# A change to a kernel

A Trainium2 kernel in raw Bass. Each change is traced through the code before it is run; then its result is given, and at the end why.

## The inputs

From the reference program:

~~~python
D_MODEL = 1024
BATCH = 1
SEQ = 1024
DEPTH = 1
DEC_BATCH = 8
DEC_SEQ = 4
PAST_LEN = 1024
PAGE_SIZE = 128
N_HEADS = 8
HEAD_DIM = 64
N_KV_HEADS = 2
GROUP = N_HEADS // N_KV_HEADS
NSA_WIDTH = N_HEADS * HEAD_DIM
KV_WIDTH = N_KV_HEADS * HEAD_DIM
CMP_LEN = 32
CMP_STRIDE = 16
CMP_HIDDEN = 128
SLC_BLK = 64
TOP_N = 16
WINDOW = 512
Q_BLOCK = 128
ROPE_THETA = 10000.0
ATTN_SCALE = HEAD_DIM ** -0.5
FORCE_BONUS = 1e4
NEG_INF = -1e30
GMLP_WIDTH = 512
GMLP_GROUPS = 8
GMLP_GROUP_DIM = GMLP_WIDTH // GMLP_GROUPS
GMLP_CHUNK = 128
N_MEM = 256
CROSS_HEADS = 4
CROSS_HEAD_DIM = D_MODEL // CROSS_HEADS
CROSS_SCALE = CROSS_HEAD_DIM ** -0.5
D_FF = -(-8 * D_MODEL // (3 * 256)) * 256
NORM_EPS = 1e-6
IN_SIZES = (NSA_WIDTH, KV_WIDTH, KV_WIDTH, KV_WIDTH, KV_WIDTH, KV_WIDTH, KV_WIDTH, N_HEADS * 3,
            GMLP_WIDTH, GMLP_WIDTH, D_MODEL, D_MODEL)
IN_WIDTH = sum(IN_SIZES)
IN_SPLITS = tuple(sum(IN_SIZES[:i + 1]) for i in range(len(IN_SIZES) - 1))
~~~

The reference program's inputs, by name, type and shape:

~~~text
x_prompt: float32 [1, 1024, 1024]
x_sample: float32 [8, 4, 1024]
mem_prompt: float32 [1, 256, 1024]
cache_cmp_k: float32 [1, 80, 128, 2, 64]
cache_cmp_v: float32 [1, 80, 128, 2, 64]
cache_slc_k: float32 [1, 80, 128, 2, 64]
cache_slc_v: float32 [1, 80, 128, 2, 64]
page_table: int32 [8, 8]
state_win_k: float32 [1, 8, 512, 2, 64]
state_win_v: float32 [1, 8, 512, 2, 64]
cache_mem_k: float32 [1, 8, 256, 4, 256]
cache_mem_v: float32 [1, 8, 256, 4, 256]
g_mix: float32 [1, 1024]
w_in: float32 [1, 1024, 4376]
cmp_pe: float32 [1, 2, 32, 64]
cmp_w1: float32 [1, 2, 32, 64, 128]
cmp_w2: float32 [1, 2, 128, 64]
gmlp_ln_g: float32 [1, 512]
gmlp_ln_b: float32 [1, 512]
gmlp_ws: float32 [1, 8, 128, 128]
gmlp_bs: float32 [1, 8, 128]
w_branch_a: float32 [1, 512, 1024]
w_branch_b: float32 [1, 512, 1024]
w_out: float32 [1, 1024, 1024]
g_cross: float32 [1, 1024]
g_mem: float32 [1, 1024]
w_cq: float32 [1, 1024, 1024]
w_ck: float32 [1, 1024, 1024]
w_cv: float32 [1, 1024, 1024]
w_co: float32 [1, 1024, 1024]
g_ffn: float32 [1, 1024]
w_gate: float32 [1, 1024, 2816]
w_up: float32 [1, 1024, 2816]
w_down: float32 [1, 2816, 1024]
g_final: float32 [1024]
~~~

## The kernel

This version passes the check below. Parts that the changes do not touch are left out, as marked.

~~~python
from contextlib import ExitStack, nullcontext
import numpy as np
import concourse.bass as bass
from concourse import mybir
ALU = mybir.AluOpType
ACT = mybir.ActivationFunctionType
F32 = mybir.dt.float32
F32R = mybir.dt.float32r
I32 = mybir.dt.int32
X = mybir.AxisListType.X
P = 128
D = 1024
KD = D // P
NP = 1024
NB = 8
NS = 4
TS = NB * NS
T = NP + TS
NT = NP // P
CH = 3
C = T // CH
HD = 64
G = 4
CMP = 63
SRC = NB + 1
PAIRS = 512
PAGES = 8
N_POOL = 80
WIN = 512
NM = 256
# ... lines 31 to 33 left out
NEG = -1e30
# ... lines 35 to 49 left out
    causal = np.concatenate([np.zeros((P, NP - P), np.float32), diag], axis=1)
# ... lines 51 to 85 left out
class Chain:
    def __init__(self, eng, sem):
        self.eng, self.sem, self.n = eng, sem, 0
    def __call__(self, ins):
        self.n += 1
        ins.then_inc(self.sem, 1)
        self.eng.wait_ge(self.sem, self.n)
class SplitStream:
    def __init__(self, sb, sem, ctx, name, depth, sets, rounds_on_act=False, loads=2, later=False, raw=None):
        self.sets, self.rounds_on_act, self.loads = sets, rounds_on_act, loads
        self.raw = sb(ctx, f"{name}_raw", [P, 2, depth, P]) if raw is None else raw
        self.w_hi, self.w_lo = [None, None], [None, None]
        if not later:
            self.place_halves(sb, ctx, name, depth)
        self.w_in = [sem(f"{name}_w{s}") for s in range(2)]
        self.rounded, self.split, self.passed, self.done, self.freed = (
            sem(f"{name}_{x}") for x in ("rounded", "split", "passed", "done", "freed"))
    def load_tile(self, sp, it, step, m, copies):
        sp.wait_ge(self.split, step * it + (m + 1))
        for dst, src in copies:
# ... lines 106 to 140 left out
        last = first + tiles - 2
# ... lines 142 to 175 left out
    def multiply(self, pe, first, tiles, groups, ready=None):
# ... lines 177 to 179 left out
    def place_halves(self, sb, ctx, name, depth, slots=(0, 1)):
# ... lines 181 to 188 left out
    def take_tile(self, eng, it, step, m, use, n=0):
# ... lines 190 to 204 left out
def products(ps, hi, lo, depth=KD):
    return lambda b, c: [(ps[b][:, 0:C], 0, [(hi[:, k, cols(c)], lo[:, k, cols(c)]) for k in range(depth)])]
def flat(x):
    return x.rearrange("p a t -> p (a t)")
# ... lines 209 to 213 left out
    at = b * PAGES + q * half
# ... lines 215 to 227 left out
BOTH = 2 * CMP
# ... lines 229 to 231 left out
    def __init__(self, sem):
        self.table_in, self.rows_in, self.scaled, self.turned, self.kept = (sem(f"mem_{x}") for x in ("table", "rows", "scaled", "turned", "kept"))
        self.squared, self.rooted, self.inverted = (sem(f"mem_{x}") for x in ("squared", "rooted", "inverted"))
        self.done, self.key_kept, self.full, self.row_kept, self.stored = (sem(f"mem_{x}") for x in ("done", "key_kept", "full", "row_kept", "stored"))
        self.key_w_in, self.w_in = [sem(f"mem_key_w{n}") for n in range(4)], [sem(f"mem_w{h}") for h in range(2)]
    def place(self, spare):
        self.normed, self.rows, self.keys = (flat(spare[:, n:n + 2, :])[:, 0:2 * D] for n in (0, 4, 6))
        self.normed, self.keys = (x.rearrange("p (k c) -> p k c", k=KD) for x in (self.normed, self.keys))
# ... lines 240 to 255 left out
    def __init__(self, sem, sb, ctx):
        self.ws, self.tril = sb(ctx, "ws", [P, 8, P]), sb(ctx, "tril", [P, P])
        self.lane, self.bias = sb(ctx, "lane", [TS, 8, TS]), sb(ctx, "bias", [P, 4, P])
        self.ln_g, self.ln_b = sb(ctx, "ln_g", [P, 512]), sb(ctx, "ln_b", [P, 512])
        self.loaded, self.ws_in = sem("gm_loaded"), sem("gm_ws_in")
# ... lines 261 to 270 left out
    def __init__(self, sem, sb, ctx, mem):
        self.mem = mem
        self.home = sb(ctx, "hid", [P, 2 * 2 * SRC * CMP])
        self.kv = self.home[:, 0:12 * P].rearrange("p (s n c) -> p s n c", s=2, n=6)
        self.gv = self.home[0:TS, 12 * P:12 * P + 512]
        self.kv_out, self.gv_out = [sem(f"kv_out{s}") for s in range(2)], sem("gv_out")
        self.count = [0, 0]
# ... lines 278 to 284 left out
    def __init__(self, nc, sem, ctx):
        self.causal, self.hidden = (ctx.enter_context(nc.sbuf_tensor(name, shape, F32, side="right"))
                                    for name, shape in (("causal", [P, NP]), ("hidden", [P, NT, CMP])))
        self.loaded = sem("mask_in")
# ... lines 289 to 295 left out
    def __init__(self, sem, name, src, hi, lo, gain=None):
        self.src, self.hi, self.lo, self.gain = src, hi, lo, gain
        self.rounded, self.split = sem(f"{name}_x_rounded"), sem(f"{name}_x_split")
# ... lines 299 to 314 left out
    def __init__(self, sem, name, xT, hi, lo, gain, ones, eps, scratch, sq):
        super().__init__(sem, name, [xT[:, k] for k in range(KD)], hi, lo, gain)
        self.xT, self.ones, self.eps = xT, ones, eps
        self.part, self.root = (scratch[:, C * CH * a:C * CH * (a + 1)].rearrange("p (k t) -> p k t", t=C) for a in range(2))
        self.sq = sq
        self.cleared, self.squares, self.spread, self.rooted, self.ready = (
            sem(f"{name}_{x}") for x in ("cleared", "squares", "spread", "rooted", "ready"))
# ... lines 322 to 348 left out
    at = slice(n * P, (n + 1) * P)
# ... lines 350 to 355 left out
def build(nc, i, o):
    with ExitStack() as top, nc.allow_non_contiguous_dma(reason="small tables"):
        taken = []
        def sem(name):
            taken.append(nc.alloc_semaphore(name))
            return taken[-1]
# ... lines 362 to 365 left out
        def sb(ctx, name, shape, dt=F32):
            return ctx.enter_context(nc.sbuf_tensor(name, shape, dt))
        def sb_right(ctx, name, shape, dt=F32):
            return ctx.enter_context(nc.sbuf_tensor(name, shape, dt, side="right"))
        def banks(ctx, n):
            return [ctx.enter_context(nc.psum_tensor(f"bank{k}_{nc.next_id()}", [P, 512], F32)) for k in range(n)]
        ident = sb(top, "ident", [P, P])
# ... lines 373 to 381 left out
        with ExitStack() as mid:
            qk = sb(mid, "qk", [P, 10, T])
            wide = mid.enter_context(ExitStack())
            tail = mid.enter_context(ExitStack())
            with ExitStack() as mix:
                uv = sb(mix, "uv", [P, 8, T])
                with ExitStack() as early:
                    mem = Memory(sem)
                    with ExitStack() as first:
                        gr = first.enter_context(nc.sbuf_tensor("gr", [P, T], F32, side="right"))
                        xT = first.enter_context(nc.sbuf_tensor("x_first", [P, KD, T], F32, side="right"))
                        with ExitStack() as parts:
                            hi, lo = halved(parts, "mix")
                            mem.place(xT)
                            project(nc, i, sem, sb, banks, xT, x_kept, hi, lo, qk, uv, gr, gate_kept, ident, ones, eps, gains, G_MIX, mem)
                        vtok = sb(mix, "vtok", [P, NT, 2, P])
                        gates = sb(mix, "gates", [P, NT + 1, 24])
                        ck = sb(mix, "ck", [P, SRC, CMP])
                        cv = sb(mix, "cv", [CMP, SRC, P])
                        table = sb(mix, "table", [1, NB * PAGES], I32)
                        both = sb(mix, "ck_both", [P, BOTH]), sb(mix, "cv_both", [P, P])
                        w1 = sb(early, "w1", [P, 2, 16, P])
                        pe_in = sb(early, "pe_in", [P, 2, 16])
                        mem.w = sb(early, "mem_w", [P, 2, KD, 512])
                        key_pages = [mem.w[:, b // 4].rearrange("p k c -> p (k c)").rearrange("p (b j c) -> p b j c", b=4, j=4)[:, b % 4] for b in range(NB)]
                        page_in = [[[sem(f"page_in{k}_{b}_{q}") for q in range(2)] for b in range(NB)] for k in range(2)]
                        rows_out = RowStores(sem, sb, early, mem)
                        with ExitStack() as parts:
                            tables = RowTables(sem, sb, parts)
                            rope(nc, i, sem, sb, banks, qk, ident, eps, gains[:, G_MEM], mem, tables, rows_out.home[:])
# ... lines 412 to 425 stand in the diff
                        attend_sample(nc, i, o, sem, sb, banks, qk, uv, vtok, gates, ck, cv, oT, ident, table, keys, key_in, st, both)
                    clear_semaphores()
# ... lines 428 to 430 left out
                    merge(nc, i, sem, sb, banks, st, oT, uv, qk, hi, lo, gate_kept, to_out)
            xT = sb(mid, "xT", [P, KD, T])
            with ExitStack() as held:
# ... lines 434 to 436 left out
                with ExitStack() as parts:
                    late = LateNorm(sem, "cq", xT, hi, lo, gains[:, G_CROSS], ones, eps, flat(qk[:, 8:10, :]), sb(parts, "cq_sq", [P, C])[:])
# ... lines 439 to 464 left out
        ps = banks(ctx, 6)
        tp = banks(ctx, 2)
# ... lines 467 to 480 left out
        x_stored, sigmoid_done, chain = sem("x_stored"), sem("sigmoid_done"), sem("mix_chain")
# ... lines 482 to 695 left out
        done, sin_done, cos_done = sem("roped"), sem("rope_sin"), sem("rope_cos")
# ... lines 697 to 765 left out
def rows_and_gmlp(nc, i, o, sem, sb, banks, gT, qk, uv, vtok, gates, ident, table, w1, pe_in, mem, mk_kept, tables, rows_out, key_pages, page_in):
    with ExitStack() as ctx:
        ws, tril, lane, bias, ln_g, ln_b, loaded, ws_in = (
            tables.ws, tables.tril, tables.lane, tables.bias, tables.ln_g, tables.ln_b, tables.loaded, tables.ws_in)
# ... lines 770 to 782 left out
        copied, v_kept, v_rooted, var_ready, chain, vn_ready, s_used = (
            sem(f"rw_{x}") for x in ("copied", "v_kept", "rooted", "var", "chain", "vn", "s_used"))
        gates_done, gv_copied = sem("gates_done"), sem("gv_copied")
        cmp_in = sem("cmp_in")
        after = []
# ... lines 788 to 794 left out
        with nc.Block() as block:
# ... lines 796 to 932 left out
            def _(dve):
# ... lines 934 to 960 left out
                def spatial(t):
# ... lines 962 to 964 left out
                    if t < NT:
                        dve.tensor_tensor(sp_t[:, s], y, bias[:], ALU.add).then_inc(s_used, 1)
                    else:
                        dve.tensor_tensor(sp_t[:, s, :, 0:TS].rearrange("p a (b i) -> p a b i", b=NB),
                                          y[:, :, 0:TS].rearrange("p a (b i) -> p a b i", b=NB),
                                          bias[:, :, 0:NS].unsqueeze(2).to_broadcast([P, 4, NB, NS]), ALU.add).then_inc(s_used, 1)
                    dve.wait_ge(s_used, t + 1)
                    dve.tensor_tensor(uv[:, 0:4, at(t)], sp_t[:, s, :, 0:r], uv[:, 0:4, at(t)], ALU.mult)
                dve.wait_ge(loaded, 16 * 5)
                dve.wait_ge(lane_full, 1)
                dve.tensor_tensor(wlane[:].rearrange("p g (b i) -> p g b i", b=NB),
                                  mem_ps[1][0:TS, 0:8 * NS].rearrange("p (g i) -> p g i", g=8).unsqueeze(2).to_broadcast([TS, 8, NB, NS]),
                                  lane[:].rearrange("p g (b i) -> p g b i", b=NB), ALU.mult).then_inc(lane_kept, 1)
                layer_norm(0)
                for t in range(NT + 1):
# ... lines 980 to 986 stand in the diff
        hid = rows_out.home[:].rearrange("p (k h n) -> p k h n", k=2, h=2)
        first_pairs = sb(ctx, "pairs", [P, 2, 5, 8, PAIRS // 8])
        pairs = [flat(uv[:, 4:8, :])[:, 0:2 * 4 * PAIRS].rearrange("p (h b j c) -> p h b j c", h=2, b=4, j=8), first_pairs[:]]
        value_pages = sb(ctx, "pages", [P, NB, 4, 2 * P])
        pages = [key_pages, [value_pages[:, b] for b in range(NB)]]
        ps = banks(ctx, 8)
        turned = [sem(f"pair_turned{a}") for a in range(2)]
# ... lines 994 to 1000 stand in the diff
            return range(b0, min(b1, NB))
        first_turn = [0]
# ... lines 1003 to 1009 left out
        with nc.Block() as block:
# ... lines 1011 to 1013 left out
            def _(sp):
# ... lines 1015 to 1017 left out
                rows_out.wait_memory(sp)
# ... lines 1019 to 1022 left out
            def _(pool):
                for b in range(4, NB):
                    gather(pool, mybir.EngineType.Pool, 0, b, 1)
                rows_out.wait_memory(pool)
                for b in range(NB):
                    gather(pool, mybir.EngineType.Pool, 1, b, 1)
                pool.memset(cv_both[:], 0.0)
                pool.memset(ck_both[:], 0.0).then_inc(cleared, 1)
# ... lines 1031 to 1037 stand in the diff
                    k = CMP_STEPS[s][0]
                    b, q = paged(s)[n], first_turn[s] + n
                    for half in range(2):
                        pe.wait_ge(page_in[k][b][half], 8 * PAGES)
# ... lines 1042 to 1047 left out
                def output(s):
# ... lines 1049 to 1057 left out
                    else:
                        for b in range(b0, b1):
                            for h in range(2):
                                at = P * ((b - b0) % 4) + HD * h
                                last = pe.matmul(ps[6 + (b - b0) // 4][0:CMP, at:at + HD], hid[:, 1, h, b * CMP:(b + 1) * CMP], w2[:, 1],
                                                 start=True, stop=True, skip_group_check=True)
                    last.then_inc(out_done, 1)
                for n in range(4):
                    turn(0, n)
                for s, (k, n) in enumerate(CMP_STEPS):
                    b0, b1 = CMP_HALF[n]
# ... lines 1069 to 1074 stand in the diff
                        if s == 2 and h == 0:
                            pe.wait_ge(out_kept, 1)
                        for j in range(16):
                            if n == 0 and h == 0:
                                bias = pe.matmul(ps[7 - k][:, 0:1], w1[:, k, j], pe_in[:, k, j:j + 1], start=j == 0, stop=j == 15)
                                if j == 15:
                                    bias.then_inc(bias_sum, 1)
# ... lines 1082 to 1094 left out
            def keep(eng, a, copy, s, which):
                k, n = CMP_STEPS[s]
                for m in which:
                    if s >= 2:
                        eng.wait_ge(summed, 2 * (s - 1))
                    if m < len(paged(s)):
                        q = first_turn[s] + m
                        eng.wait_ge(turned[a], q + 1)
                        src = [ps[2 * a + q % 2][HD * h:HD * h + HD, :].rearrange("p (c j) -> p j c", j=8) for h in range(2)]
                    else:
                        src = [qk[HD * h:HD * h + HD, 4 + k, 0:NP].rearrange("p (c j a) -> p a j c", j=8, a=2)[:, a] for h in range(2)]
# ... lines 1106 to 1111 left out
            def _(act):
                def gelu(s, h):
# ... lines 1114 to 1116 left out
                    act.activation(hid[:, k, h, b0 * CMP:b1 * CMP], ps[4 + h][:, 0:(b1 - b0) * CMP],
                                   ACT.Gelu_apprx_tanh, bias=pe_sum[:, k:k + 1]).then_inc(gelu_done, 1)
                keep(act, 0, act.copy, 0, range(4))
                rows_out.wait_rows(act)
                for s in range(4):
                    n = len(sources(s + 1)) if s < 3 else 0
# ... lines 1123 to 1128 stand in the diff
            @block.vector
            def _(dve):
                def keep_out(s):
# ... lines 1132 to 1134 left out
                    if k == 0:
                        dve.tensor_copy(ck[:, b0:b1, :].rearrange("p b n -> p (b n)"), ps[6 + n][:, 0:(b1 - b0) * CMP]).then_inc(out_kept, 1)
                        return
                    for m in range(b0, b1, 4):
                        e = min(m + 4, b1)
                        dve.tensor_copy(cv[:, m:e, :].rearrange("p b c -> p (b c)"), ps[6 + (m - b0) // 4][0:CMP, 0:(e - m) * P]).then_inc(out_kept, 1)
                keep(dve, 1, dve.tensor_copy, 0, range(4))
                for s in range(4):
                    n = len(sources(s + 1)) if s < 3 else 0
                    keep(dve, 1, dve.tensor_copy, s + 1, range(0, min(n, 3))) if n else None
                    if s in (0, 2):
# ... lines 1146 to 1156 stand in the diff
        window = sb(ctx, "window", [P, 5 * P])
        cs = sb(ctx, "cs", [P, 2, 8, CMP])
        kept_probs = sb(ctx, "probs", [P, RING - 1, 2, NP])
        probs = [kept_probs[:, 0], kept_probs[:, 1], kept_probs[:, 2], flat(qk[:, 4:6, :])[:, 0:2 * NP].rearrange("p (h c) -> p h c", h=2)]
        turned = flat(uv[:, 4:8, :])[:, 0:32 * P].rearrange("p (u h b c) -> p u h b c", u=2, h=2, b=8)
        c_turned = sb(ctx, "c_turned", [BOTH, 2, G, P])
        low = sb(ctx, "low", [P, 4, 2])
        total = sb(ctx, "total", [P, 4, 2])
        factor = sb(ctx, "factor", [P, 4, 2])
        cmx = sb(ctx, "cmx", [P, 2, 8])
        ctotal = sb(ctx, "ctotal", [P, 2, 8])
        s_banks = banks(ctx, 4)
        tp = banks(ctx, 2)
        out = banks(ctx, 2)
        ck_both, cv_both = both[0], both[1][0:BOTH]
        window_in, cv_in, win_out = sem("window_in"), sem("at_cv_both"), sem("win_out")
        score, lowered, expd, divided, normed, pt, pv, out_kept, chain = (
            sem(f"at_{x}") for x in ("score", "lowered", "exp", "divided", "normed", "pt", "pv", "out_kept", "chain"))
        kept = [sem(f"at_kept{k}") for k in range(2)]
        c_low, c_shift, c_exp, c_factor, c_normed = (sem(f"at_c_{x}") for x in ("low", "shift", "exp", "factor", "normed"))
        units = [(t, n // 2, ("sel", "win")[n % 2]) if n >= 0 else (t, None, "cmp") for t in range(NT) for n in range(-1, 8)]
# ... lines 1178 to 1183 stand in the diff
            n = blocks(u) * P
            return [(0, 8 * CMP)] if units[u][2] == "cmp" else [(c, min(512, n - c)) for c in range(0, n, 512)]
        def groups(u):
            nb = blocks(u)
            if units[u][2] == "cmp":
                return [(None, 0, G)]
            return [(h, b, min(b + 4, nb)) for h in range(2) for b in range(0, nb, 4)]
        first_piece, first_low, first_group = [0], [0], [0]
# ... lines 1192 to 1198 left out
        with nc.Block() as block:
# ... lines 1200 to 1211 left out
            def _(pool):
                def shift(t):
                    pool.wait_ge(c_low, t + 1)
                    pool.tensor_tensor(cs[:, t % 2], cs[:, t % 2], cmx[:, t % 2].unsqueeze(2).to_broadcast([P, 8, CMP]), ALU.subtract).then_inc(c_shift, 1)
                def norm_cmp(t):
                    pool.wait_ge(c_factor, t + 1)
                    pool.tensor_tensor(cs[:, t % 2], cs[:, t % 2], ctotal[:, t % 2].unsqueeze(2).to_broadcast([P, 8, CMP]), ALU.mult).then_inc(c_normed, 1)
                def norm(u):
                    t, g, kind = units[u]
                    n = blocks(u) * P
                    pool.wait_ge(divided, plain(u) + 1)
                    for h in range(2):
# ... lines 1224 to 1232 stand in the diff
                        else:
                            norm(u + 1)
                    if u + 3 < len(units) and units[u + 3][2] == "cmp":
                        shift(units[u + 3][0])
            @block.tensor
            def _(pe):
                def scores(u):
# ... lines 1240 to 1242 left out
                    for n, (c, w) in enumerate(pieces(u)):
                        piece = first_piece[u] + n
                        if piece >= 2:
                            pe.wait_ge(lowered, lows_to(piece - 2))
# ... lines 1247 to 1250 left out
                        else:
                            tile = 6 if kind == "sel" else 8
                            for h in range(2):
                                at = slice(HD * h, HD * h + HD)
                                last = pe.matmul(s[h][:, 0:w], qk[at, g, qt], qk[at, tile, k0 + c:k0 + c + w], start=True, stop=True,
                                                 tile_position=(HD * h, 0))
                        last.then_inc(score, 1)
                def turn(u, half):
                    t, _, kind = units[u]
                    for n, (h, b0, b1) in enumerate(groups(u)):
                        if n // 2 != half:
                            continue
                        q = first_group[u] + n
                        if kind == "cmp":
                            pe.wait_ge(c_normed, t + 1)
                        else:
                            pe.wait_ge(normed, 2 * plain(u) + h + 1)
                        if q >= 2:
                            pe.wait_ge(kept[q % 2], q // 2)
# ... lines 1270 to 1279 stand in the diff
                    if kind == "cmp":
                        return
                    o_ps = out[g % 2]
                    for q in range(first_group[u + 1] - 2, first_group[u + 1]):
                        pe.wait_ge(kept[q % 2], q // 2 + 1)
                    if kind == "sel":
                        if u == 1:
                            pe.wait_ge(cv_in, 32)
                        if t or g >= 2:
                            pe.wait_ge(out_kept, G * t + g - 1)
                        pe.matmul(o_ps[:, 0:P], cv_both[:], c_turned[:, t % 2, g], start=True, stop=False, skip_group_check=True)
                    k0 = 0 if kind == "sel" else max(t - 4, 0)
                    for b in range(blocks(u)):
                        for h in range(2):
                            last = pe.matmul(o_ps[HD * h:HD * h + HD, 0:P], vtok[:, k0 + b, int(kind == "win"), HD * h:HD * h + HD],
# ... lines 1295 to 1305 stand in the diff
                        values(u - 1)
                values(len(units) - 1)
            def keep(eng, copy, which, u, half):
                for n, (h, b0, b1) in enumerate(groups(u)):
                    q = first_group[u] + n
                    if q % 2 != which or n // 2 != half:
                        continue
                    eng.wait_ge(pt, q + 1)
# ... lines 1314 to 1326 left out
            def _(act):
                def exp(u):
                    t, _, kind = units[u]
                    if kind == "cmp":
                        act.wait_ge(c_shift, t + 1)
                        flat_cs = cs[:, t % 2].rearrange("p h n -> p (h n)")
                        act.activation(flat_cs, flat_cs, ACT.Exp).then_inc(c_exp, 1)
                        return
                    n = blocks(u) * P
                    for h in range(2):
                        act.wait_ge(lowered, first_low[u + 1] - 1 + h)
                        pr = probs[u % RING][:, h, 0:n]
                        act.activation(pr, pr, ACT.Exp, bias=low[:, u % 4, h:h + 1], scale=-1.0,
                                       accum_out=total[:, u % 4, h:h + 1]).then_inc(expd, 1)
                def keep_out(u):
# ... lines 1342 to 1352 stand in the diff
                        keep_out(u - 1)
                keep_out(len(units) - 1)
            @block.vector
            def _(dve):
                ch = Chain(dve, chain)
                def lower(u, half):
                    t, _, kind = units[u]
                    if half >= len(pieces(u)):
                        return
# ... lines 1362 to 1368 stand in the diff
                        dve.wait_ge(lowered, first_low[u + 1])
                        ch(dve.tensor_reduce(cmx[:, t % 2], cs[:, t % 2], X, ALU.max))
                        dve.tensor_scalar(cmx[:, t % 2], cmx[:, t % 2], NEG / 10, None, ALU.max).then_inc(c_low, 1)
                        return
                    n = blocks(u) * P
# ... lines 1374 to 1381 stand in the diff
                        if half > 0:
                            dve.wait_ge(lowered, first_low[u] + 2 * half - 1 + h)
                        dve.tensor_tensor_reduce(probs[u % RING][:, h, c:c + w], s_banks[2 * ((first_piece[u] + half) % 2) + h][:, 0:w],
                                                 mask[:, c:c + w], -1.0, 3e38 if half == 0 else low[:, u % 4, h:h + 1],
                                                 ALU.add, ALU.min, low[:, u % 4, h:h + 1]).then_inc(lowered, 1)
                def divide(u):
                    t, _, kind = units[u]
                    if kind == "cmp":
                        s = t % 2
                        dve.wait_ge(c_exp, t + 1)
                        ch(dve.tensor_reduce(ctotal[:, s], cs[:, s], X, ALU.add))
                        ch(dve.tensor_scalar(ctotal[:, s], ctotal[:, s], 1e-30, None, ALU.max))
                        ch(dve.reciprocal(ctotal[:, s], ctotal[:, s]))
                        gate = gates[:, t, :].rearrange("p (h g j) -> p g h j", h=2, g=4)[:, :, :, 0]
                        by_group = ctotal[:, s].rearrange("p (g h) -> p g h", g=4)
                        dve.tensor_tensor(by_group, by_group, gate, ALU.mult).then_inc(c_factor, 1)
# ... lines 1398 to 1414 stand in the diff
    W_AT, S_AT = 0, 1020
    CMPC, ROWG, SC0, SC1 = 0, 128, 176, 208
    with ExitStack() as ctx:
        spare = flat(uv[:, 4:8, :])
        own_value = sb(ctx, "own_value", [P, 12, P])
        values = [x.rearrange("p (j c) -> p j c", j=12) for x in (
            spare[:, 0:12 * P], spare[:, 12 * P:24 * P], vtok[:].rearrange("p t s c -> p (t s c)")[:, 0:12 * P])]
        values += [own_value[:]] + [keys[:, b] for b in range(4)]
        probs = [qk[:, 4:6, :].rearrange("p a t -> p (a t)"), sb(ctx, "probs_s", [P, SEL0 + NP])[:]]
# ... lines 1424 to 1427 left out
        small, same = both
# ... lines 1429 to 1442 left out
        tp = banks(ctx, 2)
        out, misc = banks(ctx, 2)
        LOWC, SUMC, INVC, LEAST, PICK = range(5)
        LOW = {"win": 5, "sel": 6}
        SUM = {"win": 7, "sel": 8}
        INV = {"win": 9, "sel": 10}
        loaded, zeroed, q_ready, masks_set, drop_set, drop_ready = (
            sem(f"sa_{x}") for x in ("loaded", "zeroed", "q", "masks", "drop_set", "drop"))
        c_score, c_low, c_exp, c_norm, by_block, summed = (sem(f"sa_c_{x}") for x in ("score", "low", "exp", "norm", "block", "sum"))
        block_kept, score, lowered, expd, normed, pv, row_kept, chain = (
            sem(f"sa_{x}") for x in ("block_kept", "score", "lowered", "exp", "normed", "pv", "row_kept", "chain"))
# ... lines 1454 to 1456 left out
        units = [("key", n) for n in range(9)] + [("cmp", 0)] + [("key", n) for n in range(9, 24)]
# ... lines 1458 to 1529 left out
                def scores(grp):
                    for n in range(12 * grp + 10, 12 * grp + 12):
                        after("key", n)
                    if grp:
                        pe.wait_ge(lowered, 3)
                    for m in range(5):
                        for bb in range(4):
                            b = 4 * grp + bb
                            k = keys[:, b].rearrange("p j c -> p (j c)")
                            new_k = slice(NP + NS * b, NP + NS * b + NS)
                            at, rhs = ((S_AT + NS, k[:, 0:512]), (S_AT + NS + 512, k[:, 512:1024]), (W_AT, k[:, 1024:1536]),
                                       (W_AT + WIN, qk[:, 8, new_k]), (S_AT, qk[:, 6, new_k]))[m]
                            last = pe.matmul(wide[32 * bb:32 * bb + 32, at:at + rhs.shape[-1]], q_rows[:, b, :], rhs, start=True, stop=True,
                                             skip_group_check=True, tile_position=(0, 32 * bb))
                    last.then_inc(score, 1)
# ... lines 1545 to 1631 left out
                def exp(grp, kind):
                    at, n = span(kind)
                    act.wait_ge(lowered, 3 * grp + (1 if kind == "win" else 3))
                    p = probs[grp][:, at:at + n]
                    act.activation(p, p, ACT.Exp, bias=one[:, LOW[kind], grp:grp + 1], scale=-1.0,
                                   accum_out=one[:, SUM[kind], grp:grp + 1]).then_inc(expd, 1)
# ... lines 1638 to 1691 left out
                def lower(grp, part):
                    if part == 0:
                        dve.wait_ge(score, grp + 1)
                        dve.wait_ge(masks_set, 5)
                    elif part == 1:
                        dve.wait_ge(drop_set, grp + 1)
                    else:
                        dve.wait_ge(lowered, 3 * grp + 2)
                    kind = "win" if part == 0 else "sel"
                    at, src, n, mask = ((WIN0, W_AT, WIN + NS, mask_w[:]), (SEL0 - NS, S_AT, NS + 512, mask_s[grp][:, 0:NS + 512]),
                                        (SEL0 + 512, S_AT + NS + 512, 512, mask_s[grp][:, NS + 512:NS + NP]))[part]
                    low = one[:, LOW[kind], grp:grp + 1]
                    dve.tensor_tensor_reduce(probs[grp][:, at:at + n], wide[:, src:src + n], mask, -1.0, low if part == 2 else 3e38,
                                             ALU.add, ALU.min, low).then_inc(lowered, 1)
# ... lines 1706 to 1732 left out
        ps = banks(ctx, 6)
        parts = Parts(sem, "ab", [oT[:, k] for k in range(4)] + [uv[:, k] for k in range(4)], hi, lo)
        sg_used, chain = sem("ab_sg_used"), sem("ab_chain")
# ... lines 1736 to 1795 left out
def add_product(nc, name, sem, banks, w, st, m0, parts, done_chunks, xT, late, next_copies, x_kept=None):
# ... lines 1797 to 1799 left out
        ps = banks(ctx, 6)
# ... lines 1801 to 1864 left out
        ps = banks(ctx, 6)
# ... lines 1866 to 1912 left out
        ps = [psum[:, b // 2, 512 * (b % 2):512 * (b % 2) + 512] for b in range(6)]
        sums = [psum[:, 3, 512 * b:512 * b + 512] for b in range(2)]
        gain_in, turned, squared, rooted, divided, done = (sem(f"y_{x}") for x in ("gain", "turned", "squared", "rooted", "divided", "done"))
# ... lines 1916 to 1922 left out
        silu, chain = sem("ff_silu"), sem("ff_chain")
        plan, at = [], m0
# ... lines 1925 to 2088 left out
    units = [(t, h) for t in range(NT) for h in range(4)]
    N, AHEAD = len(units), 3
    with ExitStack() as ctx:
        probs = sb(ctx, "cprobs", [P, 4, NM])
        turned = sb(ctx, "cturned", [P, 2, NM])
        top_, total, one_over = (sb(ctx, f"cp_{x}", [P, 4]) for x in ("top", "total", "one_over"))
        s_banks = banks(ctx, 4)
        tp = banks(ctx, 2)
        out = banks(ctx, 2)
        score, peak, expd, divided, normed, pt, pt_kept, pv, out_kept = (
            sem(f"cp_{x}") for x in ("score", "peak", "exp", "divided", "normed", "pt", "pt_kept", "pv", "out"))
# ... lines 2100 to 2106 left out
                def scores(u):
                    t, h = units[u]
                    if u >= 4:
                        pe.wait_ge(expd, u - 3)
                    for k in range(2):
                        last = pe.matmul(s_banks[u % 4][:, 0:NM], qk[:, 2 * h + k, t * P:(t + 1) * P], mkT[:, 2 * h + k, :], start=k == 0, stop=k == 1)
                    last.then_inc(score, 1)
# ... lines 2114 to 2147 left out
                def exp(u):
                    act.wait_ge(peak, u + 1)
                    if u >= 4:
                        act.wait_ge(pt, u - 3)
                    act.activation(probs[:, u % 4], s_banks[u % 4][:, 0:NM], ACT.Exp, bias=top_[:, u % 4:u % 4 + 1],
                                   accum_out=total[:, u % 4:u % 4 + 1]).then_inc(expd, 1)
# ... lines 2154 to 2169 left out
                def divide(u):
                    dve.wait_ge(expd, u + 1)
                    if u >= 4:
                        dve.wait_ge(normed, u - 3)
                    dve.reciprocal(one_over[:, u % 4:u % 4 + 1], total[:, u % 4:u % 4 + 1]).then_inc(divided, 1)
# ... lines 2175 to 2196 left out
        probs = sb(ctx, "cs_probs", [P, 2, NM])
        turned = sb(ctx, "cs_turned", [P, 2, 2, P])
        one = sb(ctx, "cs_one", [P, 2, 4])
        tp = banks(ctx, 4)
        sc = banks(ctx, 2)
        out = banks(ctx, 2)
        zeroed, q_ready, turns, score, peak, expd, normed, pv, chain = (
            sem(f"cs_{x}") for x in ("zeroed", "q", "turns", "score", "peak", "exp", "normed", "pv", "chain"))
        kept = [sem(f"cs_kept{k}") for k in range(2)]
        row_kept = [sem(f"cs_row_kept{k}") for k in range(2)]
        units = [("key", n) for n in range(24)] + [("prob", 0)] + [("key", n) for n in range(24, 32)]
# ... lines 2208 to 2260 left out
                def scores(grp):
                    pe.wait_ge(q_ready, KD)
                    for n in (16 * grp + 14, 16 * grp + 15):
                        after("key", n)
                    for k in range(KD):
                        for bb in range(4):
                            last = pe.matmul(sc[grp][32 * bb:32 * bb + 32, 0:NM], q_rows[:, k, 4 * grp + bb, :], kT[bb][:, k, :], start=k == 0, stop=k == KD - 1,
                                             tile_position=(0, 32 * bb), skip_group_check=True)
                    last.then_inc(score, 1)
# ... lines 2270 to 2327 left out
                def exp(grp):
                    act.wait_ge(peak, grp + 1)
                    act.activation(probs[:, grp], sc[grp][:, 0:NM], ACT.Exp, bias=one[:, grp, 0:1],
                                   accum_out=one[:, grp, 1:2]).then_inc(expd, 1)
# ... lines 2332 to 2388 left out
~~~

## The check

Each version is built for the chip and then run in the instruction-level simulator with its race detector on. The run must end, and the outputs must be finite and agree with the reference within bounds. A version can fail by a data race, a semaphore race, a deadlock, NaN or inf, wrong values, a read of memory that it has not written, or a refusal by the build. The simulator fills memory that was never written with NaN and refuses most reads of bytes that still belong to an earlier tile.

## Change 1, to the kernel above

~~~diff
--- before.py
+++ after.py
@@ -412,14 +412,15 @@
                             rows_and_gmlp(nc, i, o, sem, sb, banks, gr[0:24], qk, uv, vtok, gates, ident, table, w1, pe_in, mem, mk_kept, tables, rows_out, key_pages, page_in)
                     masked = mix.enter_context(ExitStack())
                     masks = Masks(nc, sem, masked)
-                    compress(nc, i, sem, sb, banks, qk, uv, ck, cv, ident, table, w1, pe_in, masks, key_pages, page_in, rows_out, both)
+                    first = FirstTile(sem, qk, uv)
+                    compress(nc, i, sem, sb, banks, qk, uv, ck, cv, ident, table, w1, pe_in, masks, key_pages, page_in, rows_out, both, gates, first)
                     clear_semaphores()
                 with ExitStack() as att:
                     oT = sb(att, "oT", [P, G, T])
                     with ExitStack() as sampled:
                         keys = sb(sampled, "keys", [P, NB, 12, P])
                         key_in = [sem(f"sa_key{b}") for b in range(NB)]
-                        attend_prompt(nc, i, o, sem, sb, banks, qk, uv, vtok, gates, both, cv, oT, ident, table, keys, key_in, masks)
+                        attend_prompt(nc, i, o, sem, sb, banks, qk, uv, vtok, gates, both, cv, oT, ident, table, keys, key_in, masks, first)
                         masked.close()
                         st = SplitStream(sb_right, nc.alloc_semaphore, wide, "mid", KD, 3, rounds_on_act=True, loads=3, later=True)
                         st.place_halves(sb_right, wide, "mid", KD, (0,))
@@ -980,7 +981,91 @@
                     if t < NT:
                         layer_norm(t + 1)
                     spatial(t)
-def compress(nc, i, sem, sb, banks, qk, uv, ck, cv, ident, table, w1, pe_in, masks, key_pages, page_in, rows_out, both):
+class FirstTile:
+    UNITS = 2 * G
+    def __init__(self, sem, qk, uv):
+        self.qk = qk
+        self.cs = qk[:, 4, 0:8 * CMP].rearrange("p (h n) -> p h n", h=8)
+        self.probs = [qk[:, (7, 9)[n // 4], 2 * P * (n % 4):2 * P * (n % 4 + 1)].rearrange("p (h c) -> p h c", h=2) for n in range(self.UNITS)]
+        small = flat(uv[:, 4:8, :])[:, 2 * 4 * PAIRS:2 * 4 * PAIRS + 64]
+        self.low, self.total, self.factor = (small[:, 16 * a:16 * a + 16].rearrange("p (n h) -> p n h", h=2) for a in range(3))
+        self.cmx, self.ctotal = small[:, 48:56], small[:, 56:64]
+        self.c_score, self.c_added, self.c_low, self.c_shift, self.c_exp, self.c_factor = (
+            sem(f"first_c_{x}") for x in ("score", "added", "low", "shift", "exp", "factor"))
+        self.score, self.lowered, self.exped, self.divided, self.ck_ready = (sem(f"first_{x}") for x in ("score", "lowered", "exp", "divided", "ck"))
+    def scores(self, pe, ps, ck_both):
+        pe.wait_ge(self.ck_ready, 2)
+        for g in range(G):
+            last = pe.matmul(ps[0][:, g * BOTH:(g + 1) * BOTH], self.qk[:, g, 0:P], ck_both, start=True, stop=True)
+        last.then_inc(self.c_score, 1)
+        for n in range(self.UNITS):
+            if n == 4:
+                pe.wait_ge(self.c_added, 1)
+            for h in range(2):
+                at = slice(HD * h, HD * h + HD)
+                last = pe.matmul(self.bank(ps, n, h), self.qk[at, n // 2, 0:P], self.qk[at, (6, 8)[n % 2], 0:P], start=True, stop=True,
+                                 tile_position=(HD * h, 0), skip_group_check=True)
+            last.then_inc(self.score, 1)
+    def bank(self, ps, n, h):
+        return ps[(1, 2)[h] if n < 4 else (3, 0)[h]][:, P * (n % 4):P * (n % 4) + P]
+    def shift(self, pool):
+        pool.wait_ge(self.c_low, 1)
+        pool.tensor_tensor(self.cs, self.cs, self.cmx.unsqueeze(2).to_broadcast([P, 8, CMP]), ALU.subtract).then_inc(self.c_shift, 1)
+    def norms(self, pool, gates):
+        pool.wait_ge(self.c_factor, 1)
+        pool.tensor_tensor(self.cs, self.cs, self.ctotal.unsqueeze(2).to_broadcast([P, 8, CMP]), ALU.mult)
+        for n in range(self.UNITS):
+            pool.wait_ge(self.divided, n + 1)
+            for h in range(2):
+                j = 3 * (4 * h + n // 2) + 1 + n % 2
+                pool.tensor_scalar(self.probs[n][:, h], self.probs[n][:, h], self.factor[:, n, h:h + 1], gates[:, 0, j:j + 1], ALU.mult, ALU.mult)
+    def exp(self, act, n):
+        for h in range(2):
+            act.wait_ge(self.lowered, 2 * n + h + 1)
+            act.activation(self.probs[n][:, h], self.probs[n][:, h], ACT.Exp, bias=self.low[:, n, h:h + 1], scale=-1.0,
+                           accum_out=self.total[:, n, h:h + 1]).then_inc(self.exped, 1)
+    def exps(self, act):
+        self.exp(act, 0)
+        act.wait_ge(self.c_shift, 1)
+        cs = self.cs.rearrange("p h n -> p (h n)")
+        act.activation(cs, cs, ACT.Exp).then_inc(self.c_exp, 1)
+        for n in range(1, self.UNITS):
+            self.exp(act, n)
+    def lower_compressed(self, dve, ch, ps, hidden):
+        dve.wait_ge(self.c_score, 1)
+        dve.tensor_tensor(self.cs, ps[0][:, 0:8 * CMP].rearrange("p (h n) -> p h n", h=8),
+                          hidden[:, 0].unsqueeze(1).to_broadcast([P, 8, CMP]), ALU.add).then_inc(self.c_added, 1)
+        dve.wait_ge(self.c_added, 1)
+        ch(dve.tensor_reduce(self.cmx, self.cs, X, ALU.max))
+        dve.tensor_scalar(self.cmx, self.cmx, NEG / 10, None, ALU.max).then_inc(self.c_low, 1)
+    def divide_compressed(self, dve, ch, gates):
+        dve.wait_ge(self.c_exp, 1)
+        ch(dve.tensor_reduce(self.ctotal, self.cs, X, ALU.add))
+        ch(dve.tensor_scalar(self.ctotal, self.ctotal, 1e-30, None, ALU.max))
+        ch(dve.reciprocal(self.ctotal, self.ctotal))
+        by_group = self.ctotal.rearrange("p (g h) -> p g h", g=4)
+        dve.tensor_tensor(by_group, by_group, gates[:, 0, :].rearrange("p (h g j) -> p g h j", h=2, g=4)[:, :, :, 0], ALU.mult).then_inc(self.c_factor, 1)
+    def lower(self, dve, ps, causal, n):
+        dve.wait_ge(self.score, n + 1)
+        for h in range(2):
+            dve.tensor_tensor_reduce(self.probs[n][:, h], self.bank(ps, n, h), causal[:, NP - P:NP], -1.0, 3e38,
+                                     ALU.add, ALU.min, self.low[:, n, h:h + 1]).then_inc(self.lowered, 1)
+    def divide(self, dve, n):
+        dve.wait_ge(self.exped, 2 * n + 2)
+        dve.reciprocal(self.factor[:, n], self.total[:, n]).then_inc(self.divided, 1)
+    def lowers(self, dve, ch, ps, masks, gates):
+        dve.wait_ge(masks.loaded, 32)
+        self.lower_compressed(dve, ch, ps, masks.hidden)
+        for n in range(2):
+            self.lower(dve, ps, masks.causal, n)
+        self.divide_compressed(dve, ch, gates)
+        for n in range(2, 4):
+            self.lower(dve, ps, masks.causal, n)
+        for n in range(self.UNITS):
+            self.divide(dve, n)
+            if n + 4 < self.UNITS:
+                self.lower(dve, ps, masks.causal, n + 4)
+def compress(nc, i, sem, sb, banks, qk, uv, ck, cv, ident, table, w1, pe_in, masks, key_pages, page_in, rows_out, both, gates, first):
     with ExitStack() as ctx:
         w2 = sb(ctx, "w2", [P, 2, HD])
         pe_sum = sb(ctx, "pe_sum", [P, 2])
@@ -994,7 +1079,7 @@
         kept = [sem(f"pair_kept{a}") for a in range(2)]
         summed, gelu_done, out_done, out_kept = (sem(f"cmp_{x}") for x in ("summed", "gelu", "out", "out_kept"))
         ck_both, cv_both = both[0], both[1][0:BOTH]
-        cleared = sem("cmp_cleared")
+        cleared, chain = sem("cmp_cleared"), sem("cmp_chain")
         w2_in, bias_sum, bias_kept = (sem(f"cmp_{x}") for x in ("w2", "bias_sum", "bias"))
         def paged(s):
             b0, b1 = CMP_HALF[CMP_STEPS[s][1]]
@@ -1031,7 +1116,9 @@
                 pool.wait_ge(cleared, 1)
                 pool.wait_ge(out_kept, 2)
                 for h in range(2):
-                    pool.tensor_copy(ck_both[HD * h:HD * h + HD, CMP * h:CMP * h + CMP], ck[HD * h:HD * h + HD, NB, :])
+                    pool.tensor_copy(ck_both[HD * h:HD * h + HD, CMP * h:CMP * h + CMP], ck[HD * h:HD * h + HD, NB, :]).then_inc(first.ck_ready, 1)
+                first.shift(pool)
+                first.norms(pool, gates)
             @block.tensor
             def _(pe):
                 def turn(s, n):
@@ -1069,6 +1156,8 @@
                     todo = list(range(len(paged(s + 1)))) if s < 3 else []
                     for a in range(2):
                         pe.wait_ge(kept[a], kept_to(s))
+                    if s == 3:
+                        first.scores(pe, ps, ck_both[:])
                     for h in range(2):
                         if s > 0:
                             pe.wait_ge(gelu_done, 2 * (s - 1) + h + 1)
@@ -1123,6 +1212,8 @@
                     keep(act, 0, act.copy, s + 1, range(0, min(n, 3))) if n else None
                     if s in (0, 2):
                         act.wait_ge(bias_kept, s // 2 + 1)
+                    if s == 3:
+                        first.exps(act)
                     gelu(s, 0)
                     keep(act, 0, act.copy, s + 1, range(3, n)) if n else None
                     gelu(s, 1)
@@ -1146,11 +1237,13 @@
                         k = s // 2
                         dve.wait_ge(bias_sum, k + 1)
                         dve.tensor_copy(pe_sum[:, k:k + 1], ps[7 - k][:, 0:1]).then_inc(bias_kept, 1)
+                    if s == 3:
+                        first.lowers(dve, Chain(dve, chain), ps, masks, gates)
                     if s > 0:
                         keep_out(s - 1)
                     keep(dve, 1, dve.tensor_copy, s + 1, range(3, n)) if n else None
                 keep_out(3)
-def attend_prompt(nc, i, o, sem, sb, banks, qk, uv, vtok, gates, both, cv, oT, ident, table, keys, key_in, masks):
+def attend_prompt(nc, i, o, sem, sb, banks, qk, uv, vtok, gates, both, cv, oT, ident, table, keys, key_in, masks, first):
     RING = 4
     with ExitStack() as ctx:
         causal, hidden = masks.causal, masks.hidden
@@ -1178,6 +1271,10 @@
         def blocks(u):
             t, _, kind = units[u]
             return G if kind == "cmp" else t + 1 if kind == "sel" else min(t + 1, 5)
+        done = 9
+        EARLY_EXP = {3: done, 6: done + 1}
+        def probs_of(u, h):
+            return first.probs[u - 1][:, h] if u < done else probs[u % RING][:, h]
         def plain(u):
             return u - u // 9 - 1
         def pieces(u):
@@ -1224,9 +1321,11 @@
                         j = 3 * (4 * h + g) + (1 if kind == "sel" else 2)
                         pr = probs[u % RING][:, h, 0:n]
                         pool.tensor_scalar(pr, pr, factor[:, u % 4, h:h + 1], gates[:, t, j:j + 1], ALU.mult, ALU.mult).then_inc(normed, 1)
-                shift(0)
-                norm_cmp(0)
-                for u in range(len(units)):
+                pool.sem_inc(c_shift, 1)
+                pool.sem_inc(c_normed, 1)
+                pool.sem_inc(normed, 2 * plain(done))
+                shift(1)
+                for u in range(done - 1, len(units)):
                     if u + 1 < len(units):
                         if units[u + 1][2] == "cmp":
                             norm_cmp(units[u + 1][0])
@@ -1270,10 +1369,10 @@
                         for b in range(b0, b1):
                             at = slice((b - b0) * P, (b - b0 + 1) * P)
                             if kind == "cmp":
-                                src = cs[:, t % 2, 2 * b:2 * b + 2].rearrange("p h n -> p (h n)")
+                                src = (cs[:, t % 2] if t else first.cs)[:, 2 * b:2 * b + 2].rearrange("p h n -> p (h n)")
                                 last = pe.transpose(tp[q % 2][0:BOTH, at], src, ident[:])
                             else:
-                                last = pe.transpose(tp[q % 2][:, at], probs[u % RING][:, h, b * P:(b + 1) * P], ident[:])
+                                last = pe.transpose(tp[q % 2][:, at], probs_of(u, h)[:, b * P:(b + 1) * P], ident[:])
                         last.then_inc(pt, 1)
                 def values(u):
                     t, g, kind = units[u]
@@ -1295,11 +1394,12 @@
                                              turned[:, u % 2, h, b], start=False, stop=kind == "win" and b == blocks(u) - 1,
                                              tile_position=(0, HD * h), skip_group_check=True)
                     last.then_inc(pv, 1)
-                for u in range(3):
+                pe.sem_inc(score, first_piece[done])
+                for u in range(done, done + 3):
                     scores(u)
                 for u in range(len(units)):
                     turn(u, 0)
-                    if u + 3 < len(units):
+                    if done <= u < len(units) - 3:
                         scores(u + 3)
                     turn(u, 1)
                     if u > 0:
@@ -1342,11 +1442,13 @@
                     t, g, _ = units[u]
                     act.wait_ge(pv, plain(u) + 1)
                     act.copy(oT[:, g, t * P:(t + 1) * P], out[g % 2][:, 0:P]).then_inc(out_kept, 1)
-                exp(0)
-                exp(1)
+                act.sem_inc(c_exp, 1)
+                act.sem_inc(expd, 2 * plain(done))
                 for u in range(len(units)):
                     keep(act, act.copy, 1, u, 0)
-                    if u + 2 < len(units):
+                    if u in EARLY_EXP:
+                        exp(EARLY_EXP[u])
+                    if done <= u < len(units) - 2:
                         exp(u + 2)
                     keep(act, act.copy, 1, u, 1)
                     if u > 0 and units[u - 1][2] == "win":
@@ -1362,7 +1464,7 @@
                     if kind == "cmp":
                         dve.wait_ge(score, first_piece[u] + 1)
                         s = s_banks[2 * (first_piece[u] % 2)]
-                        if t >= 2:
+                        if t >= 3:
                             dve.wait_ge(pt, first_group[u - 18] + 1)
                         dve.tensor_tensor(cs[:, t % 2], s[:, 0:8 * CMP].rearrange("p (h n) -> p h n", h=8),
                                           hidden[:, t].unsqueeze(1).to_broadcast([P, 8, CMP]), ALU.add).then_inc(lowered, 1)
@@ -1374,8 +1476,8 @@
                     mask = window if kind == "win" and t >= 4 else causal[:, NP - n:NP]
                     if kind == "win" and t == 4:
                         dve.wait_ge(window_in, 16)
-                    if u >= RING:
-                        dve.wait_ge(pt, first_group[u - RING + 1])
+                    if u >= done + RING or u == done + 2:
+                        dve.wait_ge(pt, first_group[u - RING + 1] if u >= done + RING else 1)
                     c, w = pieces(u)[half]
                     dve.wait_ge(score, first_piece[u] + half + 1)
                     for h in range(2):
@@ -1398,17 +1500,22 @@
                         return
                     dve.wait_ge(expd, 2 * plain(u) + 2)
                     dve.reciprocal(factor[:, u % 4], total[:, u % 4]).then_inc(divided, 1)
-                for u in range(3):
+                dve.sem_inc(lowered, first_low[done])
+                dve.sem_inc(c_low, 1)
+                dve.sem_inc(c_factor, 1)
+                dve.sem_inc(divided, plain(done))
+                for u in range(done, done + 3):
                     lower(u, 0)
-                divide(0)
                 for u in range(len(units)):
                     keep(dve, dve.tensor_copy, 0, u, 0)
-                    if u + 1 < len(units):
+                    if u == 6:
+                        divide(done)
+                    if done <= u < len(units) - 1:
                         divide(u + 1)
-                    if u + 3 < len(units):
+                    if done <= u < len(units) - 3:
                         lower(u + 3, 0)
                     keep(dve, dve.tensor_copy, 0, u, 1)
-                    if u + 3 < len(units):
+                    if done <= u < len(units) - 3:
                         lower(u + 3, 1)
 def attend_sample(nc, i, o, sem, sb, banks, qk, uv, vtok, gates, ck, cv, oT, ident, table, keys, key_in, st, both):
     WIN0, CMP0, SEL0, X0, XN = 0, 516, 583, 512, 71
~~~

### Trace

1. Hunks in order.
 - Callers: `FirstTile` is created before `compress` and passed to `compress` and `attend_prompt`.
 - The new class holds tile 0's scores in qk tiles 4, 7 and 9, its small tables in uv columns 4096 to 4159, and eleven semaphores.
 - `compress`: adds `cmp_chain`. Pool increments `ck_ready`, shifts and norms. PE, ACT and DVE run the first tile's work at s == 3 on `ps[0..3]`.
 - `attend_prompt`: `done = 9`, `EARLY_EXP`, `probs_of`. Pool, PE, ACT and DVE pre-increment c_shift, c_normed, normed, score, c_exp, expd, lowered, c_low, c_factor and divided. Their loops skip score, lower, exp, divide and norm for units 0 to 8, and two `pt` waits change.

2. Sizes. `flat(uv[:, 4:8, :])` is 4 * 1056 = 4224 columns. `pairs[0]` and `turned` both end at 4096, and the small region is 4096 to 4160, so it fits and touches neither. `first.probs` uses columns 0 to 1023 of tiles 7 and 9, so the sample columns from 1024 up are untouched. Tile 4's cs is columns 0 to 503.

3. Is qk tile 4 still a source when cs is written? `keep` reads it for k = 0 only. PE waits `kept[a] >= kept_to(s)` at s == 3 for both engines before `first.scores`, and DVE writes cs only after c_score. The body of `kept_to` is left out, but those waits guard the same pair buffers and banks for step 3. The values of tiles 7 and 9 that `attend_prompt` uses come from `vtok`.

4. Can the new part of `compress` hang? PE needs ck_ready 2, and Pool needs out_kept 2. DVE gives the second out_kept in its s = 2 trip (`keep_out(1)`), ahead of its remaining keeps for step 3, which PE awaits anyway. Then c_score 1 lets DVE add (c_added 1), which frees PE's n == 4. c_low 1 lets Pool shift. DVE's lower(0) gives lowered 2, ACT runs exp(0), then waits c_shift, then c_exp 1. DVE lowers 1, divides the compressed part, lowers 2 and 3, and then divide(0) waits exped 2. ACT's exp(n) waits lowered 2n + 2. At n = 3 DVE divides 3 on exped 8 and lowers 7, whose score 8 PE gives after c_added. At n = 7 it waits exped 16, the last of ACT. No cycle.

5. PSUM banks in `first`. `bank` puts h = 0 of units 0 to 3 at columns 0, 128, 256 and 384 of `ps[1]`, and h = 1 in `ps[2]`. PE issues all four without waiting on DVE, and DVE's lower(0) waits only score 1. So may a DVE read of bank 1 overlap PE's write of unit 1 in the same bank? The bytes are disjoint, but the Trainium skill's PSUM page says a TensorE write and a VectorE access of one bank and quadrant collide whatever the columns. In time, DVE first does a 504-column add, a reduce and a small op after c_score, while PE runs eight fp32 matmuls of 128 columns. Units 4 to 7 in `ps[3]` and `ps[0]` have the same form, with lower(4) only after divide(0). Overlap is possible and depends on timing; it stays open as a possible fault. The two row tiles use separate banks, so that rule is kept.

6. Same-engine dependencies. DVE's cs add waits c_added before the reduce, cmx and ctotal go through `Chain`, and the final ops signal c_low and c_factor. Pool's cs multiply waits c_factor, which follows c_exp. Pool's probs multiply waits divided, which follows exped. These hold.

7. Now `attend_prompt`, the pre-increments against the counts. Tile 0 is units 0 (cmp) and 1 to 8 (plain), eight plain units. Pieces: one each, so first_piece[9] = 9. Lows: 1 + 16, so first_low[9] = 17. Score and lowered match: DVE's unit 9 waits score 10, which scores(9) gives.

8. Those of normed, expd and divided use `plain(done)`. `plain(u)` is `u - u // 9 - 1`. plain(1) = 0, plain(8) = 7, plain(9) = 9 - 1 - 1 = 7, plain(10) = 8. For a cmp unit it repeats the index of the unit before it, so the count of plain units before 9 is plain(9) + 1 = 8. The increments come out as normed 14, expd 14 and divided 7, where 16, 16 and 8 plain completions are skipped. Does a wait need the missing ones?

9. PE: `turn(u, 0)` for a plain unit waits `normed >= 2 * plain(u) + h + 1`. Unit 1: 1 and 2. Unit 7: 13 and 14, met. Unit 8: h = 0 needs 15, h = 1 needs 16. normed is 14, so PE stops at turn(8, 0) until Pool increments normed.

10. Pool: after shift(1) the loop starts at u = 8, whose u + 1 = 9 is cmp, giving norm_cmp(1) with c_normed only. This needs c_factor 2 from divide(9), which DVE does at u == 6, after ACT's exp(9) at u == 3; both are reachable. Then u = 9 calls norm(10): `pool.wait_ge(divided, plain(u) + 1)` is divided >= 9. That is Pool's first real increment of normed.

11. DVE: divided is 7 after its pre-increment. The cmp divide raises c_factor, not divided. divide(10) runs in trip u = 9 and divide(11) in trip u = 10. Before those comes trip u = 8 with `keep(dve, dve.tensor_copy, 0, u, 0)`. first_group[8] = 1 + 2 * 7 = 15, so unit 8's groups are q = 15 and 16. Both have n // 2 = 0, and DVE (which 0) takes 16 and waits pt >= 17. pt is 15 while PE stands at turn(8, 0).

12. The cycle is closed: PE needs normed 15 from Pool's norm(10), Pool needs divided 9 from DVE's trips 9 and 10, and DVE needs pt 17 from PE. ACT likewise stands at q = 15, needing pt 16, before it reaches exp(11). No other printed instruction raises normed or divided. Even past that point, divide(10) would wait expd 18 with 14 + 2 = 16 given by exp(10).

13. The other edges. probs[3] overlays first.cs; unit 11 waits pt 1, which comes after unit 0's only group has been transposed. Unit 27 waits for the transposes of cs from unit 9, since t >= 3 uses first_group[u - 18] + 1; unit 18 writes the slot that tile 0 no longer used. These are sound.

14. Weighing. The hang over normed, divided and pt follows from plain arithmetic and occurs on every schedule, near the end of tile 0 in prompt attention. The bank overlap in `compress` would be met earlier, but only if timing makes the streams coincide or the check treats it by order. The certain fault ranks first: a deadlock is expected.

Verdict before the run: it deadlocks (chance of passing: 3 in 100).

### Result

The version failed with a data race.

~~~text
PsumBankConflict: PSUM bank conflict (core 0): DVE READ(bank1_2802) and the earlier PE WRITE(bank1_2802) both use PSUM bank 1, partitions 0-31, and nothing orders them: the earlier instruction is PE instruction #3181 and engine DVE is only synchronized with PE instructions through #3176.
Prior Instruction I-4572 :  PE Matmult out=[dt.float32@bank1_2802_set+384:[[512, 128], [1, 128]]] in=[dt.float32@qk_set+8448:[[10560, 64], [1, 128]], dt.float32@qk_set+1056:[[10560, 64], [1, 128]]] start_tensor_calc=True stop_tensor_calc=True tile_size=(64, 128) tile_position=(0, 0) 
Current Instruction I-4837 : DVE TENSOR_TENSOR_REDUCE_ADD_MIN wait:S[first_score]>=1 out=[dt.float32@qk_set+7392:[[10560, 128], [1, 128]], dt.float32@uv_set+8320:[[8448, 128], [1, 1]]] in=[dt.float32@bank1_2802_set:[[512, 128], [1, 128]], dt.float32@causal_set+896:[[1024, 128], [1, 128]], 300000000000000000000000000000000000000, -1] isa_opcode=174 verify=True op_name=TENSOR_TENSOR_REDUCE_ADD_MIN rd1_en=True subdim=0 shape=CustomDveShape.TTSS imm2=0.0 row=1 perf_max=0 stateful=False 
~~~

## Trying a fix

Step 5 found this: `first_score>=1` covers PE through #3176, unit 0, while #3181 writes unit 3 at `bank1_2802` column 384. Each bank needs its fourth score, 4 or 8, before DVE reads. Steps 8 to 12's short `plain(done)` counts are mended too.

~~~diff
--- before.py
+++ after.py
@@ -1047,5 +1047,5 @@
         dve.tensor_tensor(by_group, by_group, gates[:, 0, :].rearrange("p (h g j) -> p g h j", h=2, g=4)[:, :, :, 0], ALU.mult).then_inc(self.c_factor, 1)
     def lower(self, dve, ps, causal, n):
-        dve.wait_ge(self.score, n + 1)
+        dve.wait_ge(self.score, 4 * (n // 4 + 1))
         for h in range(2):
             dve.tensor_tensor_reduce(self.probs[n][:, h], self.bank(ps, n, h), causal[:, NP - P:NP], -1.0, 3e38,
@@ -1324,5 +1324,5 @@
                 pool.sem_inc(c_shift, 1)
                 pool.sem_inc(c_normed, 1)
-                pool.sem_inc(normed, 2 * plain(done))
+                pool.sem_inc(normed, 2 * (plain(done) + 1))
                 shift(1)
                 for u in range(done - 1, len(units)):
@@ -1444,5 +1444,5 @@
                     act.copy(oT[:, g, t * P:(t + 1) * P], out[g % 2][:, 0:P]).then_inc(out_kept, 1)
                 act.sem_inc(c_exp, 1)
-                act.sem_inc(expd, 2 * plain(done))
+                act.sem_inc(expd, 2 * (plain(done) + 1))
                 for u in range(len(units)):
                     keep(act, act.copy, 1, u, 0)
@@ -1504,5 +1504,5 @@
                 dve.sem_inc(c_low, 1)
                 dve.sem_inc(c_factor, 1)
-                dve.sem_inc(divided, plain(done))
+                dve.sem_inc(divided, plain(done) + 1)
                 for u in range(done, done + 3):
                     lower(u, 0)
~~~

Score 4 follows every write of `ps[1]` and `ps[2]`, and score 8 every write of `ps[3]` and `ps[0]`. PE reaches 4 unaided and 8 after `c_added`, which DVE gives first, so no cycle forms. The starts of 16, 16 and 8 match unit 10's waits for `normed` 17, `expd` 18 and `divided` 9. What remains at risk is a left-out reader of tiles 7 or 9 or a left-out wait in `attend_prompt`. Chance of passing: 80 in 100.

The patched version passed the check.

The run confirms that the patched version passes the whole check; it was not run on a chip. The two waits, `score` 4 and 8, cure the bank fault by ordering the writes before the reads. They give up the overlap of DVE's lowering with PE's later scores of the same four units. The three mended counts rest on arithmetic: no run tested them alone, and none showed the hang. The printed lines show no other place to mend.

## Why change 1 failed

The rule is in the message and on the PSUM page of the Trainium skill: a TensorE write and a VectorE read of one bank and quadrant must be ordered, even at disjoint columns. Before the change, tile 0's plain scores ran in `attend_prompt`, where each piece had a bank per head, DVE waited for that piece's `score`, and PE waited for `lowered` before it reused the pair.

On a chip the page gives PSUM_COLLISION and wrong reads if the accesses overlap; nothing but timing prevents that in the failing version.

The trace in hindsight. Step 5 named the pair of accesses and the rule, then left the matter as "depends on timing", weighing DVE's earlier add and reduce against eight matmuls. Duration orders nothing. The race detector asks for an edge, and the wait covers unit 0 alone. Step 14 therefore ranked wrongly: the edge is missing on every schedule, and `compress` runs before `attend_prompt`.

The second fault of steps 8 to 12 recounts correctly: `plain(9)` is 7, while eight plain units were skipped. No run shows the hang, since the race stopped the check first.

To carry over. When several PE results are packed into one PSUM bank and another engine starts reading after the first, count which PE instruction the reader's wait covers and treat every later write to that bank and quadrant as unordered, whatever the columns or the expected timing, unless another wait orders it before or after the read.
